# Dilated-window attention, spatial gating and memory attention with output projection and normalisation

A Trainium2 kernel in Tile, and a series of changes to it. Each change is traced through the code, then its result is given.

Projection passes leave queries, keys, values, gates and side branches in DRAM tiles; an attention loop and an output projection with residual and normalisation follow. In the projections, F32 operands are split into a high and a low F32R part, and three matmuls per pair accumulate in PSUM. The attention is a software pipeline: `slot(n)` runs `stage1` up to 17 groups ahead, `exps` one group ahead, `transposes` for group n and `pv` for group n - 1. During the last 31 slots `Output.beside` loads and splits output weights into slots of SBUF tags as the attention gives them up, and `run` then works through 16 row blocks. Tracked tile dependences supply the semaphores, and inside `tc.manual_schedule` PE, ACT and DVE keep the order of the code.

## The inputs

The reference program's inputs, by name, type and shape:

~~~text
x: float32 [1, 4096, 1024]
mem: float32 [1, 256, 1024]
norm_g: float32 [1, 1024]
mem_norm_g: float32 [1, 1024]
w_in: float32 [1, 1024, 4608]
sg_ln_g: float32 [1, 512]
sg_ln_b: float32 [1, 512]
sg_w: float32 [1, 8, 128, 128]
sg_b: float32 [1, 8, 128]
w_mem_kv: float32 [1, 1024, 1024]
w_out: float32 [1, 1536, 1024]
rel_bias: float32 [32, 8]
final_norm_g: float32 [1024]
~~~

## The kernel

This version passes the check below. Parts that the changes do not touch are left out, as marked.

~~~python
import math
from contextlib import ExitStack
import numpy as np
import concourse.bass as bass
import concourse.tile as tile
from concourse import mybir
from concourse.masks import make_identity
F32 = mybir.dt.float32
F32R = mybir.dt.float32r
AF = mybir.ActivationFunctionType
ALU = mybir.AluOpType
AX = mybir.AxisListType
PSUM = bass.MemoryType.PSUM
DRAM = bass.MemoryType.DRAM
S = 4096
D = 1024
KT = 8
P = 128
TT = 512
NT = S // TT
NR = 16
NI = 256
HI = 128
NH = 8
HD = 64
CFG = (1, 4, 16)
EPS = 1e-6
NEG = -1e30
RL = 384
def f(ap):
    return ap.bitcast(F32)
def sig(t, r4):
    return t.rearrange("p (u a b i) -> p a u i b", a=4, b=4, i=4)[:, r4]
def nat(t, r4):
    return t.rearrange("p (u i b a) -> p a u i b", a=4, b=4, i=4)[:, r4]
class Builder:
    def __init__(self, ctx, tc, a):
        self.ctx, self.tc, self.nc, self.a = ctx, tc, tc.nc, a
        nc = self.nc
        self.const = ctx.enter_context(tc.tile_pool(name="const", bufs=1))
        self.dram = ctx.enter_context(tc.tile_pool(name="dram", bufs=1, space=DRAM))
        c = self.const
        self.ident = c.tile([P, P], F32, name="ident")
        make_identity(nc, self.ident)
        self.mhalf = c.tile([P, 8], F32, name="mhalf")
        nc.gpsimd.memset(self.mhalf, -1.0)
        nc.scalar.activation(self.mhalf, self.mhalf, AF.Copy, scale=0.5)
        self.g_in = c.tile([P, KT], F32, name="g_in")
        nc.sync.dma_start(self.g_in, a["norm_gT"])
        self.g_q = c.tile([P, KT], F32, name="g_q")
        nc.vector.tensor_scalar_mul(self.g_q, self.g_in, HD ** -0.5)
        self.g_mem = c.tile([P, KT], F32, name="g_mem")
        nc.sync.dma_start(self.g_mem, a["mem_norm_gT"])
        self.rs_x = c.tile([P, S // P], F32, name="rs_x")
        self.rs_m = c.tile([P, 2], F32, name="rs_m")
        def dt(name, shape):
            t = self.dram.tile(shape, F32, name=name)
            setattr(self, name, t)
        dt("qH", [512, S])
        dt("qL", [512, S])
        dt("kH", [512, S])
        dt("kL", [512, S])
        dt("v1", [S, NH * 2 * HD])
        dt("v4", [S, NH * 2 * HD])
        dt("vF", [S, NH * HD])
        dt("rD", [1, S])
        dt("rM", [1, 256])
        dt("ysg", [S, 512])
        dt("ymT", [512, S])
        dt("GT", [512, S])
        dt("oH", [512, S])
        dt("oL", [512, S])
        dt("lD", [NH, S])
        dt("iD", [NH, S])
        dt("rowD", [3, NH, RL])
        dt("tabD", [NH, P, 3 * 256])
    def after(self, inst, prev):
        if prev is not None:
            self.tc.add_manual_dep(inst.ins, prev.ins.name, mybir.DependencyInfo(mybir.DependencyClass.NoSync, mybir.DependencyReason.DATA),
                                   reason="order")
    def rsqrt(self, out, ss, n, pool):
        nc = self.nc
        w = ss.shape[1]
        t = pool.tile([P, 8], F32, name="rsq_t", tag="rsq_t", bufs=2)
        nc.vector.tensor_scalar(t[:, :w], ss, 1.0 / n, EPS, ALU.mult, ALU.add)
        nc.gpsimd.tensor_tensor(out, t[:, :w], self.mhalf[:, :w], ALU.pow)
    def bias_tables(self, p, pp):
        nc, a = self.nc, self.a
        rb = p.tile([33, NH], F32, name="rb", bufs=1)
        nc.sync.dma_start(rb[:32], a["rel_bias"])
        nc.gpsimd.memset(rb[32:33], NEG)
        for c in range(3):
            oh = p.tile([33, RL], F32, name="oh", bufs=2)
            nc.sync.dma_start(oh, a["onehot"][:, c, :])
            yield
            ps = pp.tile([P, 512], F32, name="btps", tag="misc", bufs=1)
            nc.tensor.matmul(ps[:NH, :RL], rb, oh, start=True, stop=True)
            rows = p.tile([NH, RL], F32, name="rows", bufs=2)
# ... lines 99 to 101 left out
        for i in range(3 * NH + 2):
            yield
            if i < 3 * NH:
                c, h = divmod(i, NH)
                raws[i] = p.tile([P, 256], F32, name="btraw", bufs=3)
                src = self.rowD[c, h]
                nc.sync.dma_start(raws[i], bass.AP(src.tensor, src.offset, [[1, P], [1, 256]]))
            if i >= 2:
                c, h = divmod(i - 2, NH)
                nr = NR // CFG[c]
                tab = p.tile([P, 256], F32, name="bttab", bufs=2)
# ... lines 113 to 123 left out
    def load_w_kt(self, i, src, g, kt):
        nc = self.nc
        pool = self.px if i == 0 else self.pw
        raw = self.px.tile([P, 512], F32, name="raw", tag="raw", bufs=5)
        nc.sync.dma_start(raw, src[kt * P:(kt + 1) * P, :])
        h = pool.tile([P, 512], F32R, name="wh", tag="wh%d" % i, bufs=8)
        lo = pool.tile([P, 512], F32R, name="wl", tag="wl%d" % i, bufs=8)
        nc.scalar.activation(h, raw, AF.Copy, scale=g[:, kt:kt + 1])
        nc.vector.scalar_tensor_tensor(lo, raw, g[:, kt:kt + 1], f(h), ALU.mult, ALU.subtract)
        return h, lo
    def load_w(self, i, src, g):
        hl = [self.load_w_kt(i, src, g, kt) for kt in range(KT)]
        return [x[0] for x in hl], [x[1] for x in hl]
    def w_in(self, c):
        return self.a["w_in"][:, c:c + 512]
    def load_x_kt(self, src, kt, n=TT):
        nc = self.nc
        raw = self.px.tile([P, 512], F32, name="raw", tag="raw", bufs=5)
        nc.sync.dma_start(raw[:, :n], src[kt * P:(kt + 1) * P, :])
        h = self.px.tile([P, TT], F32R, name="xh", tag="xh", bufs=10)
        lo = self.px.tile([P, TT], F32R, name="xl", tag="xl", bufs=10)
        nc.scalar.copy(h[:, :n], raw[:, :n])
        nc.vector.tensor_sub(lo[:, :n], raw[:, :n], f(h[:, :n]))
        return h, lo
    def load_x(self, src, n=TT):
        hl = [self.load_x_kt(src, kt, n) for kt in range(KT)]
        return [x[0] for x in hl], [x[1] for x in hl]
    def mm3(self, out, pairs):
        nc = self.nc
        n = len(pairs)
        for i, ((lh, ll), (rh, rl)) in enumerate(pairs):
            nc.tensor.matmul(out, lh, rh, start=i == 0, stop=False)
            nc.tensor.matmul(out, lh, rl, start=False, stop=False)
            nc.tensor.matmul(out, ll, rh, start=False, stop=i == n - 1)
    def proj_T(self, ps, W, X, cb, n=TT):
        c = slice(cb * P, (cb + 1) * P)
        self.mm3(ps[:, :n], [((W[0][k][:, c], W[1][k][:, c]), (X[0][k][:, :n], X[1][k][:, :n])) for k in range(KT)])
    def proj_N(self, ps, W, X, st):
        c = slice(st * P, (st + 1) * P)
        self.mm3(ps, [((X[0][k][:, c], X[1][k][:, c]), (W[0][k], W[1][k])) for k in range(KT)])
    def split(self, pool, src, shape, tag, bufs, scale=None):
        nc = self.nc
        h = pool.tile(shape, F32R, name=tag + "h", tag=tag + "h", bufs=bufs)
        lo = pool.tile(shape, F32R, name=tag + "l", tag=tag + "l", bufs=bufs)
        nc.scalar.copy(h, src)
        nc.vector.tensor_sub(lo, src, f(h))
        return h, lo
    def proj_T_outer(self, pss, W, X, cbs, mid=None):
        for k in range(KT):
            for ps, cb in zip(pss, cbs):
                c = slice(cb * P, (cb + 1) * P)
                for i, (l, r) in enumerate(((W[0][k][:, c], X[0][k]), (W[0][k][:, c], X[1][k]), (W[1][k][:, c], X[0][k]))):
                    self.nc.tensor.matmul(ps, l, r, start=k == 0 and i == 0, stop=k == KT - 1 and i == 2,
                                          skip_group_check=True)
    def pass_a(self):
        nc, tc, a = self.nc, self.tc, self.a
        with tc.tile_pool(name="pa", bufs=2, reuse_waits="tile") as p, \
                tc.tile_pool(name="ppa", bufs=2, space=PSUM, reuse_waits="tile") as pp:
            def acc():
                return pp.tile([P, 512], F32, name="acc", tag="acc", bufs=7)
            def values(T, X, rs):
                for j in range(4):
                    ps = acc()
                    self.proj_N(ps, self.Wv, X, j)
                    t = p.tile([P, TT], F32, name="t")
                    nc.vector.tensor_scalar_mul(t, ps, rs[:, j:j + 1])
                    vt = p.tile([P, NH, 2, HD], F32R, name="vt")
# ... lines 191 to 196 left out
                    for u in range(2):
                        U = 8 * T + 2 * j + u
# ... lines 199 to 203 left out
            def mem_rstd():
                ss = p.tile([P, 4], F32, name="ss")
                for j in range(2):
                    self.sumsq(p, ss, j, a["mem"][j * P:(j + 1) * P, :])
                self.rsqrt(self.rs_m, ss[:, :2], D, p)
            bt = self.bias_tables(p, pp)
            for T in range(NT):
# ... lines 211 to 215 left out
                else:
                    X = self.load_x(xs)
                ss = p.tile([P, 4], F32, name="ss")
# ... lines 219 to 227 left out
                rsb = self.bcast(p, pp.tile([P, 512], F32, name="pr", tag="misc", bufs=1), rs, 4)
# ... lines 229 to 232 left out
                rsn = p.tile([1, TT], F32, name="rsn")
# ... lines 234 to 239 left out
                for W, done, dh, dl in ((Wq, pq, self.qH, self.qL), (Wk, pk, self.kH, self.kL)):
                    for cb in range(4):
# ... lines 242 to 246 left out
                        t = p.tile([P, TT], F32, name="t")
# ... lines 248 to 262 left out
    def sumsq(self, p, ss, j, src):
        xn = p.tile([P, D], F32, name="xn")
        self.nc.sync.dma_start(xn, src)
        self.nc.scalar.activation(xn, xn, AF.Square, accum_out=ss[:, j:j + 1])
    def bcast(self, p, pr, rs, n):
        for j in range(n):
            self.nc.tensor.matmul(pr[:, j * P:(j + 1) * P], rs[:, j:j + 1].broadcast_to([P, P]), self.ident,
                                  start=True, stop=True)
        rsb = p.tile([P, TT], F32, name="rsb", bufs=2)
        self.nc.scalar.copy(rsb[:, :n * P], pr[:, :n * P])
        return rsb
    def pass_b(self):
        nc, tc, a = self.nc, self.tc, self.a
        w_in = a["w_in"]
        with tc.tile_pool(name="pb", bufs=1, reuse_waits="tile") as p, tc.tile_pool(name="ppb", bufs=2, space=PSUM, reuse_waits="tile") as pp:
            rsn = p.tile([P, S // P], F32, name="rsn")
            nc.sync.dma_start(rsn, self.rD.rearrange("a (c p) -> p (a c)", p=P), allow_slow_non_contiguous=True)
            raw = p.tile([P, 8, P], F32, name="sgraw", tag="u")
            nc.sync.dma_start(raw, a["sg_wT"])
            sw = self.split(p, raw, [P, 8, P], "sgw", 1)
            sgb = p.tile([P, 8], F32, name="sgb")
            nc.sync.dma_start(sgb, a["sg_bT"])
            lng = p.tile([P, 512], F32, name="lng")
            nc.sync.dma_start(lng, a["sg_ln_g"].broadcast_to([P, 512]))
            lnb = p.tile([P, 512], F32, name="lnb")
            nc.sync.dma_start(lnb, a["sg_ln_b"].broadcast_to([P, 512]))
            W = {0: self.Wvv}
            for T in range(NT):
                X = self.load_x(a["xT"][:, T * TT:(T + 1) * TT])
                vvh = p.tile([P, 4, 512], F32R, name="vvh")
                vvl = p.tile([P, 4, 512], F32R, name="vvl")
                u = p.tile([P, 4, 512], F32, name="u", tag="u")
                for j in range(4):
                    rs = rsn[:, 4 * T + j:4 * T + j + 1]
                    ps = pp.tile([P, 512], F32, name="acc", tag="acc", bufs=4)
                    self.proj_N(ps, W[0], X, j)
                    t = p.tile([P, 512], F32, name="t", tag="t1", bufs=3)
                    nc.scalar.activation(t, ps, AF.Gelu_apprx_tanh, scale=rs)
                    st = p.tile([P, 6], F32, name="st", bufs=2)
                    nc.vector.bn_stats(st, t)
                    mv = p.tile([P, 2], F32, name="mv", bufs=2)
                    nc.vector.bn_aggr(mv, st)
                    rv = p.tile([P, 1], F32, name="rv", bufs=2)
# ... lines 306 to 315 left out
                for j in range(4):
                    rs = rsn[:, 4 * T + j:4 * T + j + 1]
                    ps = pp.tile([P, 512], F32, name="acc", tag="acc", bufs=4)
                    self.proj_N(ps, W[1], X, j)
                    nc.scalar.activation(u[:, j, :], ps, AF.Gelu_apprx_tanh, scale=rs)
                for j in range(4):
                    rs = rsn[:, 4 * T + j:4 * T + j + 1]
                    ps = pp.tile([P, 512], F32, name="acc", tag="acc", bufs=4)
                    self.proj_N(ps, W[2], X, j)
                    t = p.tile([P, 512], F32, name="t", tag="t1", bufs=3)
                    nc.scalar.activation(t, ps, AF.Silu, scale=rs)
                    nc.vector.tensor_mul(u[:, j, :], u[:, j, :], t)
                for g in range(8):
                    if g % 2 == 0:
                        pm = pp.tile([P, 2, 256], F32, name="pm", bufs=2)
# ... lines 331 to 335 left out
    def pass_c(self, env):
        nc, tc, a = self.nc, self.tc, self.a
        sc = 128 ** -0.5
        with tc.tile_pool(name="pc", bufs=1, reuse_waits="tile") as p, \
                tc.tile_pool(name="ppc", bufs=2, space=PSUM, reuse_waits="tile") as pp:
            kmh = p.tile([P, 4, 256], F32R, name="kmh")
            kml = p.tile([P, 4, 256], F32R, name="kml")
            vmh = p.tile([P, 2, 512], F32R, name="vmh")
            vml = p.tile([P, 2, 512], F32R, name="vml")
            def block(W, X, cb, rsb):
                ps = pp.tile([P, 512], F32, name="acc", tag="acc", bufs=3)
                self.proj_T(ps, W, X, cb)
                t = p.tile([P, TT], F32, name="t", bufs=2)
                nc.vector.tensor_mul(t, ps, rsb)
                return t
            def scores(m, q):
                prs = []
                for s2 in range(2):
                    ps = pp.tile([P, 2, 256], F32, name="s", tag="s", bufs=2)
# ... lines 355 to 357 left out
                    mx = p.tile([P, 2], F32, name="mx", bufs=2)
                    nc.vector.tensor_reduce(mx, ps, AX.X, ALU.max)
                    nc.vector.tensor_scalar_mul(mx, mx, -sc)
                    pr = p.tile([P, 2, 256], F32, name="pr", bufs=3)
                    l = p.tile([P, 2], F32, name="l", bufs=2)
# ... lines 363 to 370 left out
            def transposes(prs):
                pts = []
                for mt in range(2):
                    pt = pp.tile([P, 512], F32, name="pt", tag="pt", bufs=2)
                    for s in range(4):
                        nc.tensor.transpose(pt[:, s * P:(s + 1) * P], prs[s // 2][:, s % 2, mt * P:(mt + 1) * P], self.ident)
                    pts.append(self.split(p, pt, [P, 512], "pt", 2))
                return pts
            def values(m, pts, sil, ts_):
                rows = slice(m * P, (m + 1) * P)
                om = pp.tile([P, 512], F32, name="om", bufs=1)
                self.mm3(om, [((vmh[:, mt, rows], vml[:, mt, rows]), pts[mt]) for mt in range(2)])
                y = p.tile([P, TT], F32, name="y", bufs=2)
                nc.vector.tensor_mul(y, om, sil)
                nc.sync.dma_start(self.ymT[rows, ts_], y)
            def acc(m=0):
                return pp.tile([P, 512], F32, name="acc", tag="acc", bufs=3)
            X = self.load_x(a["memT"], 256)
# ... lines 389 to 398 left out
            W = self.load_w(0, a["w_kv"][:, 512:1024], self.g_mem)
            rsb = self.bcast(p, acc(), rs, 2)
            for m in range(4):
                t = p.tile([P, TT], F32, name="t", bufs=2)
# ... lines 403 to 405 left out
            for j in range(2):
                ps = acc()
                self.proj_N(ps, W, X, j)
                t = p.tile([P, TT], F32, name="t", bufs=2)
# ... lines 410 to 414 left out
            for T in range(NT):
                ts_ = slice(T * TT, (T + 1) * TT)
                X = self.load_x(a["xT"][:, ts_])
                rsb = p.tile([P, TT], F32, name="rsb", bufs=2)
                nc.sync.dma_start(rsb, self.rD[:, ts_].broadcast_to([P, TT]))
                for m in range(4):
# ... lines 421 to 425 left out
                    sil = p.tile([P, TT], F32, name="sil", bufs=3)
# ... lines 427 to 438 left out
    def pass_g(self, env):
        nc, a = self.nc, self.a
        X = self.load_x(a["xT"][:, :TT])
        for T in range(NT):
            ts_ = slice(T * TT, (T + 1) * TT)
            p, hl = None, []
            for m in range(4):
                if p is not env["p"]:
                    p = env["p"]
                    rsb = p.tile([P, TT], F32, name="rsb", bufs=2)
                    nc.sync.dma_start(rsb, self.rD[:, ts_].broadcast_to([P, TT]))
                if T < NT - 1:
                    ps = env["acc"](m)
                    self.proj_T(ps, self.Wga, X, m)
                else:
                    if m == 0:
                        pss = [env["acc"](i) for i in range(4)]
                        self.proj_T_outer(pss, self.Wga, X, range(4))
                        yield
                    ps = pss[m]
                if T < NT - 1 and m >= 2:
                    for kt in ((0, 1), range(2, KT))[m - 2]:
                        hl.append(self.load_x_kt(a["xT"][:, (T + 1) * TT:(T + 2) * TT], kt))
                t = p.tile([P, TT], F32, name="t", bufs=env["t"])
                nc.vector.tensor_mul(t, ps, rsb)
                nc.scalar.activation(t, t, AF.Silu)
                nc.sync.dma_start(self.GT[m * P:(m + 1) * P, ts_], t)
                yield
            X = [x[0] for x in hl], [x[1] for x in hl]
    def attention(self, gates, env, right):
        nc, tc, a = self.nc, self.tc, self.a
        LAG = 5
        units = [(h, half) for h in range(NH) for half in range(2)]
        with tc.tile_pool(name="te", bufs=1, reuse_waits="tile") as te, \
                tc.tile_pool(name="atp", bufs=2, space=PSUM, reuse_waits="tile") as pp, \
                tc.tile_pool(name="atd", bufs=2, space=DRAM) as pd, ExitStack() as late, ExitStack() as mid:
            tl = tm = None
            st = {}
            self.last_pe = self.last_dve = None
            def groups(half):
                out = []
                for c, d in enumerate(CFG):
                    nr = NR // d
                    w = P // nr
# ... lines 483 to 498 left out
            def alloc_unit(u):
                h, half = units[u]
                e = {}
                if half == 0:
                    p = (te, tl)[h % 2]
                    e["k"] = p.tile([P, S], F32R, name="k")
                    e["tab"] = p.tile([P, 3, 256], F32, name="tab")
# ... lines 506 to 508 left out
                e["qhh"] = p.tile([P, S // 2], F32R, name="qhh")
                e["ql"] = p.tile([P, S // 2], F32R, name="ql")[:HD]
                e["mcol"] = te.tile([P, 48], F32, name="mcol", bufs=2)
# ... lines 512 to 514 left out
            def alloc_out(u):
                e = st[u]
                e["lcol"] = tl.tile([P, 48], F32, name="lcol", bufs=2)
                if u:
                    e["oacc"] = tl.tile([P, S // 2], F32, name="oacc", bufs=2)
                nc.gpsimd.memset(e["oacc"], 0.0)
            def load_unit(u):
# ... lines 522 to 525 left out
                L = [(e["qhh"][:HD], self.qH[hs, qs]), (e["qhh"][HD:], self.qH[hs, qs]), (e["ql"], self.qL[hs, qs])]
# ... lines 527 to 532 left out
            def stage1(u, gi, b2):
                e = st[u]
                half = units[u][1]
                G = e["groups"][gi]
                c, d, nr, w = G["c"], G["d"], G["nr"], G["w"]
                if b2 == 0:
                    n_ = max(B["n"] for B in G["blks"])
                    nb = (13 + LAG) // 3
                    e["ring"][gi] = te.tile([P, 4, n_], F32, name="ring", tag="ring%d" % n_, bufs=nb if n_ < 256 else 13 + LAG - nb)
                ring = e["ring"][gi]
                ps = pp.tile([P, 2, 256], F32, name="s", tag="s", bufs=3)
                for b1 in range(2):
                    B = G["blks"][2 * b2 + b1]
# ... lines 546 to 557 left out
                for b1 in range(2):
                    bi = 2 * b2 + b1
                    B = G["blks"][bi]
# ... lines 561 to 569 left out
            def dram4(dr):
                return bass.AP(dr.tensor, dr.offset, [[4, P], [512, 4], [1, 4]])
            def gather(e, col, tag, XQ):
                ps = pp.tile([P, 512], F32, name="x", tag="s" if tag == "m" else "pt", bufs=3)
                nc.tensor.transpose(ps[:16, :P], col[:, 0:16], self.ident)
                p = te if tag == "m" else tl
                rows = p.tile([16, P], F32, name="rows", tag=tag + "rows", bufs=2)
                nc.vector.tensor_copy(rows, ps[:16, :P])
                dr = pd.tile([2, 2048], F32, name=tag + "D", tag=tag + "D")
# ... lines 579 to 581 left out
                t2 = p.tile([P, 2, 16], F32, name="t2", tag=tag + "t2", bufs=2)
                XQ.dma_start(t2, dr.rearrange("c (i r) -> i c r", r=16))
                return t2
            def max_1(u):
                st[u]["t2"] = gather(st[u], st[u]["mcol"], "m", nc.sync)
            def max_2(u):
                e = st[u]
                t = te.tile([P, 16], F32, name="tx", bufs=2)
                self.after(nc.vector.tensor_max(t, e["mcol"][:, 32:48], e["t2"][:, 1, :]), self.last_dve)
                nc.vector.tensor_max(t, t, e["t2"][:, 0, :])
                negm = te.tile([P, 48], F32, name="negm", bufs=2)
                nc.vector.tensor_scalar_mul(negm[:, 32:48], t, -1.0)
                dr = pd.tile([2048], F32, name="nmD")
                XQ = nc.sync
                XQ.dma_start(dr.rearrange("(i r) -> i r", r=16), negm[:, 32:48])
                rows = te.tile([16, P], F32, name="nrows", bufs=2)
# ... lines 598 to 601 left out
            def max_3(u):
                e = st[u]
                ps = pp.tile([P, 512], F32, name="x", tag="s", bufs=3)
                self.after(nc.tensor.transpose(ps[:, :16], e["nrows"], self.ident[:16, :16]), self.last_pe)
                nc.vector.tensor_copy(e["negm"][:, 0:16], ps[:, :16])
            def load_v(u, gi):
                e = st[u]
                h, half = units[u]
                G = e["groups"][gi]
                d, nr, w, blks = G["d"], G["nr"], G["w"], G["blks"]
                if G["c"] < 2:
                    vt = te.tile([P, 5, P], F32R, name="vt", bufs=4)
# ... lines 614 to 616 left out
                    def ld(part, n, U, t, cnt):
                        if d == 4:
                            off = self.v4.offset + (blks[0]["cls"] * 1024 + U * 64) * 1024 + h * P
                            nc.sync.dma_start(f(vt[part:part + n, t:t + cnt, :]),
                                              bass.AP(self.v4.tensor, off, [[1024, n], [P * 1024, cnt], [1, P]]))
                        else:
                            off = self.v1.offset + U * 64 * 1024 + h * P
                            nc.sync.dma_start(f(vt[part:part + n, t:t + cnt, :]),
                                              bass.AP(self.v1.tensor, off, [[1024, n], [P * 1024, cnt], [1, P]]))
# ... lines 626 to 634 left out
                    def src(i, n, j0):
                        return bass.AP(self.vF.tensor, self.vF.offset + ((4 * G["g"] + j0) * NI + i) * 512 + h * HD,
                                       [[512, n], [2 * NI * 512, 2], [1, HD]])
# ... lines 638 to 644 left out
            def exps(u, gi, b2):
                e = st[u]
                G = e["groups"][gi]
# ... lines 648 to 652 left out
                elif u + gi:
                    e["p", gi] = tm.tile([P, 4, 256], F32, name="p", bufs=3)
# ... lines 655 to 657 left out
                for bi in (2 * b2, 2 * b2 + 1):
                    n = G["blks"][bi]["n"]
                    ix = slice(G["cols"][bi], G["cols"][bi] + 1)
                    nc.scalar.activation(pt_[:, bi, :n], ring[:, bi, :n], AF.Exp, bias=e["negm"][:, ix], scale=1.0,
                                         accum_out=e["lcol"][:, ix])
            def transposes(u, gi, b2):
                e = st[u]
                half = units[u][1]
                G = e["groups"][gi]
                c, blks = G["c"], G["blks"]
# ... lines 668 to 670 left out
                def part(bi, which):
                    B = blks[bi]
                    if c < 2:
                        return pt_[:, bi, :P] if which == 0 else pt_[:, bi, B["n"] - P:B["n"]]
                    return pt_[:, 192 * bi + 64 * (bi % 2):192 * bi + 64 * (bi % 2) + P]
                if c < 2:
                    if b2 == 0:
                        e["pt", gi] = (tm.tile([P, 4, 2, P], F32R, name="ph", bufs=2),
                                       tm.tile([P, 4, 2, P], F32R, name="pl", bufs=2))
                    ph, pl = e["pt", gi]
                    pt = pp.tile([P, 4, P], F32, name="pt", bufs=3)
                    for b1 in range(2):
                        for wh in range(2):
                            self.last_pe = nc.tensor.transpose(pt[:, 2 * b1 + wh, :], part(2 * b2 + b1, wh), self.ident)
                    hv = ph[:, 2 * b2:2 * b2 + 2].rearrange("p a b q -> p (a b) q")
                    lv = pl[:, 2 * b2:2 * b2 + 2].rearrange("p a b q -> p (a b) q")
                    if b2 and 12 * u + gi >= n1 - 15:
                        nc.vector.tensor_copy(hv, pt)
                    else:
                        nc.scalar.copy(hv, pt)
                    nc.vector.tensor_sub(lv, pt, f(hv))
                else:
                    if b2 == 0:
                        pf = tm.tile([P, 4, P], F32, name="pf", bufs=1)
                        pt = pp.tile([P, 4, P], F32, name="pt", bufs=3)
# ... lines 696 to 699 left out
                    else:
                        pq = tm.tile([P, 2, P], F32, name="pq", bufs=1)
                        pt = pp.tile([P, 4, P], F32, name="pt", bufs=3)
# ... lines 703 to 708 left out
            def pv(u, gi):
                e = st[u]
                G = e["groups"][gi]
                c, blks, g = G["c"], G["blks"], G["g"]
                o = pp.tile([P, 512], F32, name="o", bufs=2)
# ... lines 714 to 743 left out
            def finish(u):
                e = st.pop(u)
                h, half = units[u]
                XQ = nc.gpsimd if u < len(units) - 2 else nc.sync
# ... lines 748 to 751 left out
                t = tl.tile([P, 16], F32, name="tl", bufs=2)
# ... lines 753 to 757 left out
            def next_unit(u):
                alloc_unit(u)
                pend.extend(load_unit(u))
            def step1(a1, b2):
                u, gi = divmod(a1, 12)
                if gi == 4 and b2 == 0 and 0 < u < len(units) - 1:
                    next_unit(u + 1)
                if pend:
                    pend.pop(0)()
                stage1(u, gi, b2)
                if gi == 11 and b2 == 1:
                    max_1(u)
            def slot(n, fill):
                if 0 <= n + 3 < n1:
                    load_v(*divmod(n + 3, 12))
                s1 = [(self.a1 + b2 // 2, b2 % 2) for b2 in range(4)]
                if self.a1 < n + 12 + LAG and n not in (1, 4):
                    s1 = s1[:2], s1[2:]
                else:
                    s1 = s1[:1], s1[1:2]
                for b2 in range(2):
                    if 0 <= n < n1:
                        transposes(*divmod(n, 12), b2)
                    m2, m3 = n + LAG - 1, n + 1
                    if b2 == 1 and 12 <= m2 < n1 and m2 % 12 == 0:
                        max_2(m2 // 12)
                    if b2 == 0 and 12 <= m3 < n1 and m3 % 12 == 0:
                        max_3(m3 // 12)
                    for a1, b in s1[b2]:
                        if a1 < n1:
                            step1(a1, b)
                            self.a1 = a1 + b
                    if 0 <= n + 1 < n1:
                        exps(*divmod(n + 1, 12), b2)
                    fill()
                if 0 <= n - 1 < n1:
                    u, gi = divmod(n - 1, 12)
                    pv(u, gi)
                    if gi == 11:
                        finish(u)
            ET = mybir.EngineType
            with tc.manual_schedule(engines={ET.PE, ET.Activation, ET.DVE}):
                with tc.tile_pool(name="pg", bufs=2, reuse_waits="tile") as pg:
                    env["p"], env["t"] = pg, 3
                    env["acc"] = lambda m: pp.tile([P, 512], F32, name="acc", tag="pt", bufs=3) if m < 3 else \
                        pp.tile([P, 512], F32, name="acc", tag="o", bufs=2)
                    done = 0
                    for i, _ in enumerate(gates):
# ... lines 806 to 819 left out
                        if i == 26:
                            right.close()
                            tl = late.enter_context(tc.tile_pool(name="tl", bufs=1, side="right", reuse_waits="tile"))
                            st[0]["oacc"] = tl.tile([P, S // 2], F32, name="oacc", bufs=2)
                            next_unit(1)
                            while pend:
                                pend.pop(0)()
                            load_v(0, 0)
            with tc.manual_schedule(engines={ET.PE, ET.Activation, ET.DVE}):
                self.a1 = 12
                tm = mid.enter_context(tc.tile_pool(name="tm", bufs=1, side="right", reuse_waits="tile"))
                self.nz = 0
                st[0]["p", 0] = tm.tile([P, 4, 256], F32, name="p", bufs=3)
                self.vz = [tm.tile([P, 9, HD], F32, name="vz%d" % i) for i in range(2)]
                self.hz = [tm.tile([P, 2, P], F32, name="hz%d" % i) for i in range(2)]
                for t in self.vz + self.hz:
                    nc.gpsimd.memset(t, 0.0)
                load_v(0, 1)
                out = Output(self, te, tl, pp, late, mid)
                for n in range(-1, n1 + 2):
                    slot(n, out.fill)
                    out.beside(n - n1)
                out.run(a["out"])
LOAD_W = [-29, -28, -27, -26, -23, -22, -21, -20, -17, -16, -13, -12, -10, -9, -7, -6, -5, -4, -3, -1]
SPLIT_W = [-27, -26, -25, -24, -21, -20, -16, -14, -13, -11, -10, -8, -7, -5, -4, -2, -1, 0, 1]
class Output:
    def __init__(self, b, te, tl, pp, late, mid):
        self.b, self.nc, self.a = b, b.nc, b.a
        self.te, self.tl, self.pp, self.late, self.mid = te, tl, pp, late, mid
        self.W = [([None] * 12, [None] * 12) for _ in range(2)]
        self.filler = iter(())
        self.Y = [[None] * 2 for _ in range(3)]
    def weights(self, i):
        kt, cg = self.todo[i]
        raw = self.raw[i % 4]
        self.b.after(self.nc.sync.dma_start(raw, self.a["w_out"][kt * P:(kt + 1) * P, cg * 512:(cg + 1) * 512]), self.b.last_dve)
    def split_w(self, i, fast=False):
        nc = self.nc
        kt, cg = self.todo[i]
        h, lo = self.W[cg][0][kt], self.W[cg][1][kt] = next(self.place)
        raw = self.raw[i % 4]
        if fast:
            nc.scalar.copy(h, raw)
            nc.vector.tensor_sub(lo, raw, f(h))
        else:
            nc.gpsimd.tensor_copy(h, raw)
            nc.gpsimd.tensor_sub(lo, raw, f(h))
    def places(self):
        te = self.te
        def several(tag, n):
            t = te.tile([P, 2 * n, 512], F32R, name="w" + tag, tag=tag)
            for i in range(n):
                yield t[:, 2 * i], t[:, 2 * i + 1]
        yield from several("k", 4)
        yield from several("ql", 2)
        for _ in range(12):
            t = te.tile([P, 2, 512], F32R, name="wring", tag="ring256", bufs=12)
            yield t[:, 0], t[:, 1]
        for _ in range(3):
            yield [te.tile([P, 512], F32R, name="wr", tag="ring192", bufs=6) for _ in range(2)]
        yield [te.tile([P, 512], F32R, name="wv", tag="vt", bufs=4) for _ in range(2)]
        for i in range(2):
            t = self.p.tile([P, 2, 512], F32R, name="wp%d" % i)
            yield t[:, 0], t[:, 1]
    def beside(self, n):
        te, tl = self.te, self.tl
        if n < -29:
            return
        if n == -29:
            self.place = self.places()
            raw = te.tile([P, 4, 512], F32, name="raw", tag="qhh")
            self.raw = [raw[:, i] for i in range(4)]
            self.todo = [(kt, cg) for rg in (1, 2, 0) for cg in range(2) for kt in range(4 * rg, 4 * rg + 4)]
        if n in LOAD_W:
            self.weights(LOAD_W.index(n))
        if n in SPLIT_W:
            self.split_w(SPLIT_W.index(n))
        if n == -16:
            k = tl.tile([P, 2, 4, 512], F32R, name="sg", tag="k")
            self.sg = [k[:, i] for i in range(2)]
            self.mm = [tl.tile([P, 4, 512], F32R, name="mm" + t, tag=t) for t in ("qhh", "ql")]
            self.sgn = [p.tile([P, 512], F32, name="sgn", tag="tab") for p in (te, tl)]
            self.load_sg(0)
            ym = f(self.sg[1]).rearrange("p (i a) b -> p i (a b)", i=4)
            self.ym = [ym[:, i].rearrange("p (b t) -> p b t", t=NI) for i in range(2)]
            self.load_mm(0)
        if n == -14:
            self.prep_sg(0)
            self.load_sg(1)
            self.accs = [self.pp.tile([P, 512], F32, name="acc", tag="s", bufs=3) for _ in range(3)]
            self.filler = self.partial()
        if n == -12:
            self.prep_mm(0)
        if n == -8:
            self.inv_l(0)
            self.aa = [tl.tile([P, 4, 512], F32R, name="aa", tag="oacc", bufs=2)]
        if n == -6:
            self.att = []
            for i, t in enumerate((self.mm[1], self.sg[1])):
                t = f(t).rearrange("p j (b t) -> p j b t", t=NI)
                self.att.append([t[:, j] for j in range(4)])
                self.load_att(0, self.att[i], slice(2 * i, 2 * i + 2))
        if n in (-4, -3):
            i = n + 4
            if i == 0:
                self.sc = [te.tile([P, 2, NI], F32, name="sc", tag="ring192", bufs=6) for _ in range(2)]
            self.prep_att(0, self.att[i], slice(2 * i, 2 * i + 2), self.sc, self.nc.vector)
    def partial(self):
        for rg in (1, 2):
            for i in (0, 2, 1):
                yield from self.mms(self.accs[i], 0, i // 2, i % 2, (rg,))
    def fill(self):
        for _ in range(2):
            m = next(self.filler, None)
            if m:
                m()
    def inv_l(self, half):
        nc, b = self.nc, self.b
        lt = self.tl.tile([P, P], F32, name="lt", bufs=1)
        l, i = [x.rearrange("h (a t) -> h a t", t=P)[:, 16 * half:16 * half + 16, :] for x in (b.lD, b.iD)]
        nc.sync.dma_start(lt, l)
        nc.vector.reciprocal(lt, lt)
        nc.sync.dma_start(i, lt)
    def load_sg(self, r):
        ysr = self.b.ysg.rearrange("(r i) d -> r i d", r=NR)
        for hf in range(2):
            self.nc.sync.dma_start(self.sgn[hf], ysr[r, hf * P:(hf + 1) * P, :])
    def prep_sg(self, r):
        nc = self.nc
        t = self.sg[r % 2].rearrange("p (s a) (b t) -> p s (a b) t", s=2, t=NI)
        for c2 in range(2):
            ps = self.pp.tile([P, 2, NI], F32, name="tp", tag="pt", bufs=3)
            for c1 in range(2):
                for hf in range(2):
                    cb = 2 * c2 + c1
                    nc.tensor.transpose(ps[:, c1, hf * P:(hf + 1) * P], self.sgn[hf][:, cb * P:(cb + 1) * P], self.b.ident)
            h, lo = t[:, 0, 2 * c2:2 * c2 + 2], t[:, 1, 2 * c2:2 * c2 + 2]
            nc.scalar.copy(h, ps)
            nc.vector.tensor_sub(lo, ps, f(h))
        self.Y[1][r % 2] = t[:, 0], t[:, 1]
    def load_mm(self, r):
        for i in range(2):
            self.nc.sync.dma_start(self.ym[i], self.cols(self.b.ymT, r)[:, 2 * i:2 * i + 2])
    def cols(self, t, r):
        return t[:, r * NI:(r + 1) * NI].rearrange("(b p) t -> p b t", p=P)
    def prep_mm(self, r):
        t = self.mm[r % 2].rearrange("p (s a) (b t) -> p s (a b) t", s=2, t=NI)
        for i in range(2):
            h, lo = t[:, 0, 2 * i:2 * i + 2], t[:, 1, 2 * i:2 * i + 2]
            self.nc.scalar.copy(h, self.ym[i])
            self.nc.vector.tensor_sub(lo, self.ym[i], f(h))
        self.Y[2][r % 2] = t[:, 0], t[:, 1]
    def load_att(self, r, at, bs=slice(0, 4)):
        nc, b = self.nc, self.b
        oh, ol, gt, lv = at
        n = bs.stop - bs.start
        for e in range(2):
            src = bass.AP(b.iD.tensor, b.iD.offset + (2 * bs.start + e) * S + r * NI, [[0, HD], [2 * S, n], [1, NI]])
            nc.sync.dma_start(lv[e * HD:(e + 1) * HD], src)
        for t, src in ((gt, b.GT), (oh, b.oH), (ol, b.oL)):
            nc.sync.dma_start(t, self.cols(src, r)[:, bs])
    def prep_att(self, r, at, bs=slice(0, 4), sc=None, nc_mul=None):
        nc = self.nc
        oh, ol, gt, lv = at
        g, o = sc or (gt, oh)
        (nc_mul or nc.gpsimd).tensor_mul(g, gt, lv)
        nc.vector.tensor_add(o, oh, ol)
        nc.vector.tensor_mul(o, o, g)
        t = self.aa[r % 2].rearrange("p (s a) (b t) -> p s (a b) t", s=2, t=NI)
        nc.scalar.copy(t[:, 0, bs], o)
        nc.vector.tensor_sub(t[:, 1, bs], o, f(t[:, 0, bs]))
        self.Y[0][r % 2] = t[:, 0], t[:, 1]
    def mms(self, ps, r, hf, cg, rgs):
        nc = self.nc
        ts_ = slice(hf * P, (hf + 1) * P)
        wh, wl = self.W[cg]
        for rg in rgs:
            yh, yl = self.Y[rg][r % 2]
            for k in range(4):
                kt = 4 * rg + k
                for i, (l, w) in enumerate(((yh, wh), (yh, wl), (yl, wh))):
                    yield lambda l=l[:, k, ts_], w=w[kt], a=rg == 1 and k + i == 0, o=rg == 0 and k == 3 and i == 2: \
                        nc.tensor.matmul(ps, l, w, start=a, stop=o, skip_group_check=True)
    def load_xt(self, r, hf):
        self.xt[hf] = self.p.tile([P, D], F32, name="xt", bufs=2)
        self.nc.sync.dma_start(self.xt[hf], self.a["x"].rearrange("(r i) d -> r i d", r=NR)[r, hf * P:(hf + 1) * P, :])
    def resid(self, ps, hf, cg):
        x = self.xt[hf][:, cg * 512:(cg + 1) * 512]
        self.nc.vector.tensor_add(x, ps, x)
        if cg == 0:
            self.ss[hf] = self.p.tile([P, 2], F32, name="ss", bufs=2)
        junk = self.pp.tile([P, 512], F32, name="junk", tag="o", bufs=2)
        self.nc.scalar.activation(junk, x, AF.Square, accum_out=self.ss[hf][:, cg:cg + 1])
    def norm(self, out, r, hf):
        nc, p, xt = self.nc, self.p, self.xt[hf]
        ss = p.tile([P, 1], F32, name="st", bufs=2)
        nc.vector.tensor_add(ss, self.ss[hf][:, 0:1], self.ss[hf][:, 1:2])
        rs = p.tile([P, 1], F32, name="rs", bufs=2)
        self.b.rsqrt(rs, ss, D, p)
        nc.vector.scalar_tensor_tensor(xt, xt, rs, self.fg, ALU.mult, ALU.mult)
        nc.sync.dma_start(out.rearrange("(r i) d -> r i d", r=NR)[r, hf * P:(hf + 1) * P, :], xt)
        if r < NR - 1:
            self.load_xt(r + 1, hf)
    def run(self, out):
        nc, te, tl = self.nc, self.te, self.tl
        self.mid.close()
        self.p = self.late.enter_context(self.b.tc.tile_pool(name="p3", bufs=1, side="right", reuse_waits="tile"))
        for i in range(20, 23):
            self.weights(i)
        self.split_w(19, True)
        self.weights(23)
        self.aa.append(tl.tile([P, 4, 512], F32R, name="aa", tag="oacc", bufs=2))
        self.ym = [te.tile([P, 2, NI], F32, name="ym", tag="vt", bufs=4) for _ in range(2)]
        self.fg = self.p.tile([P, D], F32, name="fg")
        nc.sync.dma_start(self.fg, self.a["final_g"].broadcast_to([P, D]))
        self.xt, self.ss = [None, None], [None, None]
        for hf in range(2):
            self.load_xt(0, hf)
        for m in self.filler:
            m()
        self.load_mm(1)
        for i in range(20, 24):
            self.split_w(i, True)
        def att():
            return [self.p.tile([P, 4, NI], F32, name=n) for n in ("oh", "ol", "gt", "lv")]
        at = att()
        self.load_att(1, at)
        for r in range(NR):
            for i in range(4):
                hf, cg = divmod(i, 2)
                if r == 0 and i < 3:
                    ps, rgs = self.accs[i], (0,)
                else:
                    ps, rgs = self.pp.tile([P, 512], F32, name="acc", tag="s", bufs=3), (1, 2, 0)
                for m in self.mms(ps, r, hf, cg, rgs):
                    m()
                self.resid(ps, hf, cg)
                if i == 0 and r < NR - 1:
                    self.prep_sg(r + 1)
                    self.prep_mm(r + 1)
                    if r < NR - 2:
                        self.load_sg(r + 2)
                        self.load_mm(r + 2)
                    if r == 2:
                        self.inv_l(1)
                if i == 1:
                    self.norm(out, r, 0)
                    if r < NR - 1:
                        self.prep_att(r + 1, at)
                        if r < NR - 2:
                            at = att()
                            self.load_att(r + 2, at)
            self.norm(out, r, 1)
def build(tc, a, phases="ABCT3", dump=None):
    with ExitStack() as ctx:
        b = Builder(ctx, tc, a)
        with ExitStack() as right:
            b.px = right.enter_context(tc.tile_pool(name="px", bufs=2, side="right", reuse_waits="tile"))
            env = {}
            with tc.tile_pool(name="pw", bufs=2, reuse_waits="tile") as b.pw:
# ... lines 1080 to 1088 left out
def t5_bucket(rel):
    half = 16
    max_exact = half // 2
    ret = (rel > 0).astype(np.int32) * half
    n = np.abs(rel)
    large = max_exact + (np.log(np.maximum(n, 1).astype(np.float32) / max_exact)
                         / math.log(1024 / max_exact) * (half - max_exact)).astype(np.int32)
    large = np.minimum(large, half - 1)
    return (ret + np.where(n < max_exact, n, large)).astype(np.int32)
def onehot():
    o = np.zeros((33, 3, RL), np.float32)
    for c, d in enumerate(CFG):
        rel = 191 - np.arange(RL)
        ok = np.abs(rel) <= 64
        bk = np.where(ok, t5_bucket(rel * d), 32)
        o[bk, c, np.arange(RL)] = 1.0
    return o
# ... lines 1106 to 1129 left out
_OUT_SHAPE = (S, D)
def kernel(**inputs):
# ... lines 1132 to 1136 left out
    for name, arr in arrs.items():
        arrays[f"in_{name}"] = arr
        a[name] = nc.dram_tensor(f"in_{name}", arr.shape, mybir.dt.from_np(arr.dtype), kind="ExternalInput").ap()
    a["out"] = nc.dram_tensor("out_y", _OUT_SHAPE, F32, kind="ExternalOutput").ap()
# ... lines 1141 to 1145 left out
~~~

## The check

Each version is built for the chip and then run in the instruction-level simulator with its race detector on. The run must end, and the outputs must be finite and agree with the reference within bounds. A version can fail by a data race (a PSUM bank conflict among them), a semaphore race, a deadlock, NaN or inf, wrong values, a read of memory that it has not written, or a refusal by the build. The simulator fills memory that was never written with NaN and refuses most reads of bytes that still belong to an earlier tile. Tile gives a tile its slot at its first write; tiles of one tag take their slots in the order in which the code first writes them, while other ready work may be reordered; a deadlock over slots is found when the kernel is built.

## Change 1, to the kernel above

~~~diff
--- before.py
+++ after.py
@@ -462,7 +462,7 @@
                 t = p.tile([P, TT], F32, name="t", bufs=env["t"])
                 nc.vector.tensor_mul(t, ps, rsb)
                 nc.scalar.activation(t, t, AF.Silu)
-                nc.sync.dma_start(self.GT[m * P:(m + 1) * P, ts_], t)
+                (nc.scalar if T == NT - 1 else nc.sync).dma_start(self.GT[m * P:(m + 1) * P, ts_], t)
                 yield
             X = [x[0] for x in hl], [x[1] for x in hl]
     def attention(self, gates, env, right):
@@ -675,8 +675,8 @@
                     return pt_[:, 192 * bi + 64 * (bi % 2):192 * bi + 64 * (bi % 2) + P]
                 if c < 2:
                     if b2 == 0:
-                        e["pt", gi] = (tm.tile([P, 4, 2, P], F32R, name="ph", bufs=2),
-                                       tm.tile([P, 4, 2, P], F32R, name="pl", bufs=2))
+                        ph = e.pop("ph", None) or tm.tile([P, 4, 2, P], F32R, name="ph", bufs=2)
+                        e["pt", gi] = (ph, tm.tile([P, 4, 2, P], F32R, name="pl", bufs=2))
                     ph, pl = e["pt", gi]
                     pt = pp.tile([P, 4, P], F32, name="pt", bufs=3)
                     for b1 in range(2):
~~~

The last gate tile's `GT` stores are issued from `nc.scalar` rather than `nc.sync`, and `transposes` takes its `ph` tile from `e.pop("ph", None)` when an entry exists, allocating one otherwise. Two things are to be checked: whether each `GT` store follows the Silu that writes `t` and precedes the `load_att` reads, and whether every group with `c < 2` gets its own `ph` tile.

`nc.scalar.activation(t, t, AF.Silu)` writes `t`, and for T = 7 the store that reads `t` is issued from the same engine. Issue order alone would not do. `t` is a tracked tile, so the store waits for the Silu to complete, whichever queue issues it. `GT` is a tracked DRAM tile, and `load_att` first reads it at n = -6, so each `load_att` read waits for the stores of the columns it reads to complete. Each store is a plain F32 copy, which ACT may issue.

In `transposes`, `ph` is bound under `c < 2` and `b2 == 0`. `e.pop("ph", None)` removes any entry as it returns it, so an entry serves one group; with None, `or` calls `tm.tile` afresh. `slot(n)` runs `transposes` for n before `pv` for n - 1, and `pv` for n - 2 was called one slot earlier. Two live tiles meet `bufs=2`, and every group writes its own.

Verdict: it passes the check.

Result: the version passed the check.

## Change 2, on top of change 1

~~~diff
--- before.py
+++ after.py
@@ -453,7 +453,15 @@
                 else:
                     if m == 0:
                         pss = [env["acc"](i) for i in range(4)]
-                        self.proj_T_outer(pss, self.Wga, X, range(4))
+                        for k in range(KT):
+                            for cb, ps in enumerate(pss):
+                                w = self.Wga[0][k][:, cb * P:(cb + 1) * P]
+                                for i in range(2):
+                                    nc.tensor.matmul(ps, w, X[i][k], start=k + i == 0, stop=False, skip_group_check=True)
+                        for cb, ps in enumerate(pss):
+                            for k in range(KT):
+                                nc.tensor.matmul(ps, self.Wga[1][k][:, cb * P:(cb + 1) * P], X[0][k], start=False, stop=k == KT - 1,
+                                                 skip_group_check=True)
                         yield
                     ps = pss[m]
                 if T < NT - 1 and m >= 2:
@@ -829,6 +837,7 @@
                 self.a1 = 12
                 tm = mid.enter_context(tc.tile_pool(name="tm", bufs=1, side="right", reuse_waits="tile"))
                 self.nz = 0
+                st[0]["ph"] = tm.tile([P, 4, 2, P], F32R, name="ph", bufs=2)
                 st[0]["p", 0] = tm.tile([P, 4, 256], F32, name="p", bufs=3)
                 self.vz = [tm.tile([P, 9, HD], F32, name="vz%d" % i) for i in range(2)]
                 self.hz = [tm.tile([P, 2, P], F32, name="hz%d" % i) for i in range(2)]
@@ -840,7 +849,7 @@
                     slot(n, out.fill)
                     out.beside(n - n1)
                 out.run(a["out"])
-LOAD_W = [-29, -28, -27, -26, -23, -22, -21, -20, -17, -16, -13, -12, -10, -9, -7, -6, -5, -4, -3, -1]
+LOAD_W = [-29, -28, -27, -26, -23, -22, -21, -20, -17, -16, -13, -12, -10, -9, -7, -6, -5, -4, -3, -1, 0, 1, -1, 0]
 SPLIT_W = [-27, -26, -25, -24, -21, -20, -16, -14, -13, -11, -10, -8, -7, -5, -4, -2, -1, 0, 1]
 class Output:
     def __init__(self, b, te, tl, pp, late, mid):
@@ -851,6 +860,8 @@
         self.Y = [[None] * 2 for _ in range(3)]
     def weights(self, i):
         kt, cg = self.todo[i]
+        if i >= 22:
+            self.raw[i % 4] = self.te.tile([P, 512], F32, name="raw", tag="vt", bufs=4)
         raw = self.raw[i % 4]
         self.b.after(self.nc.sync.dma_start(raw, self.a["w_out"][kt * P:(kt + 1) * P, cg * 512:(cg + 1) * 512]), self.b.last_dve)
     def split_w(self, i, fast=False):
@@ -890,8 +901,9 @@
             raw = te.tile([P, 4, 512], F32, name="raw", tag="qhh")
             self.raw = [raw[:, i] for i in range(4)]
             self.todo = [(kt, cg) for rg in (1, 2, 0) for cg in range(2) for kt in range(4 * rg, 4 * rg + 4)]
-        if n in LOAD_W:
-            self.weights(LOAD_W.index(n))
+        for i in range(24):
+            if LOAD_W[i] == n:
+                self.weights(i)
         if n in SPLIT_W:
             self.split_w(SPLIT_W.index(n))
         if n == -16:
@@ -910,8 +922,11 @@
             self.filler = self.partial()
         if n == -12:
             self.prep_mm(0)
+        if n == -10:
+            self.load_l(0)
+        if n == -7:
+            self.inv_l(0)
         if n == -8:
-            self.inv_l(0)
             self.aa = [tl.tile([P, 4, 512], F32R, name="aa", tag="oacc", bufs=2)]
         if n == -6:
             self.att = []
@@ -919,11 +934,12 @@
                 t = f(t).rearrange("p j (b t) -> p j b t", t=NI)
                 self.att.append([t[:, j] for j in range(4)])
                 self.load_att(0, self.att[i], slice(2 * i, 2 * i + 2))
-        if n in (-4, -3):
-            i = n + 4
-            if i == 0:
-                self.sc = [te.tile([P, 2, NI], F32, name="sc", tag="ring192", bufs=6) for _ in range(2)]
-            self.prep_att(0, self.att[i], slice(2 * i, 2 * i + 2), self.sc, self.nc.vector)
+        if n == -4:
+            sc = [te.tile([P, 2, NI], F32, name="sc", tag="ring192", bufs=6) for _ in range(2)]
+            self.prep = [self.prep_att(0, self.att[i], slice(2 * i, 2 * i + 2), sc, self.nc.vector) for i in range(2)]
+        for i in range(2):
+            if n in (i - 4, i - 3):
+                next(self.prep[i], None)
     def partial(self):
         for rg in (1, 2):
             for i in (0, 2, 1):
@@ -934,12 +950,13 @@
             if m:
                 m()
     def inv_l(self, half):
-        nc, b = self.nc, self.b
-        lt = self.tl.tile([P, P], F32, name="lt", bufs=1)
-        l, i = [x.rearrange("h (a t) -> h a t", t=P)[:, 16 * half:16 * half + 16, :] for x in (b.lD, b.iD)]
-        nc.sync.dma_start(lt, l)
-        nc.vector.reciprocal(lt, lt)
-        nc.sync.dma_start(i, lt)
+        self.nc.vector.reciprocal(self.lt, self.lt)
+        self.nc.sync.dma_start(self.half_l(self.b.iD, half), self.lt)
+    def load_l(self, half):
+        self.lt = self.tl.tile([P, P], F32, name="lt", bufs=1)
+        self.nc.sync.dma_start(self.lt, self.half_l(self.b.lD, half))
+    def half_l(self, t, half):
+        return t.rearrange("h (a t) -> h a t", t=P)[:, 16 * half:16 * half + 16, :]
     def load_sg(self, r):
         ysr = self.b.ysg.rearrange("(r i) d -> r i d", r=NR)
         for hf in range(2):
@@ -985,6 +1002,7 @@
         (nc_mul or nc.gpsimd).tensor_mul(g, gt, lv)
         nc.vector.tensor_add(o, oh, ol)
         nc.vector.tensor_mul(o, o, g)
+        yield
         t = self.aa[r % 2].rearrange("p (s a) (b t) -> p s (a b) t", s=2, t=NI)
         nc.scalar.copy(t[:, 0, bs], o)
         nc.vector.tensor_sub(t[:, 1, bs], o, f(t[:, 0, bs]))
@@ -1024,10 +1042,7 @@
         nc, te, tl = self.nc, self.te, self.tl
         self.mid.close()
         self.p = self.late.enter_context(self.b.tc.tile_pool(name="p3", bufs=1, side="right", reuse_waits="tile"))
-        for i in range(20, 23):
-            self.weights(i)
         self.split_w(19, True)
-        self.weights(23)
         self.aa.append(tl.tile([P, 4, 512], F32R, name="aa", tag="oacc", bufs=2))
         self.ym = [te.tile([P, 2, NI], F32, name="ym", tag="vt", bufs=4) for _ in range(2)]
         self.fg = self.p.tile([P, D], F32, name="fg")
@@ -1061,11 +1076,13 @@
                         self.load_sg(r + 2)
                         self.load_mm(r + 2)
                     if r == 2:
+                        self.load_l(1)
                         self.inv_l(1)
                 if i == 1:
                     self.norm(out, r, 0)
                     if r < NR - 1:
-                        self.prep_att(r + 1, at)
+                        for _ in self.prep_att(r + 1, at):
+                            pass
                         if r < NR - 2:
                             at = att()
                             self.load_att(r + 2, at)
~~~

The last gate projection is reordered, `ph` is allocated early, the last four weight loads, `load_l` and `inv_l` are rescheduled, and `prep_att` becomes a generator. Two things are to be checked: whether `split_w(18)` and `split_w(19)` read the `raw` entries into which their own weights were loaded, and whether the four `vt` slots serve `raw`, `ym` and `wv` in first-write order.

`weights(22)` at n = -1 and `weights(23)` at n = 0 rebind `self.raw[i % 4]`, entries 2 and 3, to new `vt` tiles. Weight 18 was loaded into the old entry 2 at n = -3, weight 19 into the old entry 3 at n = -1. `split_w(18)` at n = 1 and `split_w(19, True)` in `run` therefore split weights 22 and 23. That is a fault of values, but slots are settled when the kernel is built, before any value exists.

Tag `vt` has `bufs=4`. After the attention's own `vt` tiles its first writes are two `raw`, two `ym` by `self.load_mm(1)`, then two `wv`; 4 + 2 + 12 + 3 = 21 places precede `wv`, so `split_w(21, True)` gets it. The first four tiles fill the tag, and `nc.scalar.copy(h, raw)` waits for a slot. The `raw` tiles are still to be read by `split_w(22, True)` and `split_w(23, True)`, the `ym` tiles by `prep_mm`. All of these copy on ACT, which `tc.manual_schedule` keeps behind the waiting copy. No holder can release, and the build deadlocks.

Verdict: it deadlocks.

Result: the version deadlocked.

~~~text
DeadlockException: Deadlock detected!
Tile wv_24815 (needed by I-24817, InstTensorCopy from kernel.py::873) is waiting for a slot of tag 'vt' of pool 'te' (bufs=4); all of that tag's slots are held by raw_24729, raw_24766, ym_24789, ym_24790.
Tile xt_24895 (needed by I-24896, InstDMACopy from kernel.py::1023) is waiting for a slot of tag 'xt' (without tag= or offset=, a tile's tag is its name) of pool 'p3' (bufs=2); all of that tag's slots are held by xt_24793, xt_24795.
Tile gt_24904 (needed by I-24908, InstDMACopy from kernel.py::997) is waiting for a slot of tag 'gt' (without tag= or offset=, a tile's tag is its name) of pool 'p3' (bufs=1); all of that tag's slots are held by gt_24827.
[cut]
~~~

## Change 3, to the kernel above

~~~diff
--- before.py
+++ after.py
@@ -453,7 +453,15 @@
                 else:
                     if m == 0:
                         pss = [env["acc"](i) for i in range(4)]
-                        self.proj_T_outer(pss, self.Wga, X, range(4))
+                        for k in range(KT):
+                            for cb, ps in enumerate(pss):
+                                w = self.Wga[0][k][:, cb * P:(cb + 1) * P]
+                                for i in range(2):
+                                    nc.tensor.matmul(ps, w, X[i][k], start=k + i == 0, stop=False, skip_group_check=True)
+                        for cb, ps in enumerate(pss):
+                            for k in range(KT):
+                                nc.tensor.matmul(ps, self.Wga[1][k][:, cb * P:(cb + 1) * P], X[0][k], start=False, stop=k == KT - 1,
+                                                 skip_group_check=True)
                         yield
                     ps = pss[m]
                 if T < NT - 1 and m >= 2:
@@ -829,6 +837,7 @@
                 self.a1 = 12
                 tm = mid.enter_context(tc.tile_pool(name="tm", bufs=1, side="right", reuse_waits="tile"))
                 self.nz = 0
+                st[0]["ph"] = tm.tile([P, 4, 2, P], F32R, name="ph", bufs=2)
                 st[0]["p", 0] = tm.tile([P, 4, 256], F32, name="p", bufs=3)
                 self.vz = [tm.tile([P, 9, HD], F32, name="vz%d" % i) for i in range(2)]
                 self.hz = [tm.tile([P, 2, P], F32, name="hz%d" % i) for i in range(2)]
~~~

The last gate tile's projection issues all products with the high weights first and those with the low weights afterwards, and a `ph` tile is requested early into `st[0]["ph"]`. Two things are to be checked: whether each of the four `pss` accumulators is started once and receives every product before it is read, and whether the early `ph` tile leaves `transposes` the slots it needs.

Each of the four `pss` tiles is `[P, 512]` F32, a whole 2 KiB bank. In the first loop `start=k + i == 0` is true once per `cb`. The Trainium skill's page "PSUM — Partial Sum Buffer" says that such a matmul clears the bits of its own bank only, so no start disturbs another sum. Each `ps` receives 16 products of `self.Wga[0]` with `X[0]` and `X[1]`, then 8 of `self.Wga[1]` with `X[0]`; `stop` falls on the 24th. All 96 matmuls stand before the `yield`, and `nc.vector.tensor_mul(t, ps, rsb)` after it waits for them. The sums are complete when read.

`st[0]["ph"]` is requested under tag `ph` with `bufs=2`. `transposes` requests its own `ph`, stores it in `e["pt", gi]` and writes `hv`, a view of that tile and not of the early one. A slot is given at the first write, so the bare request takes none. `slot(n)` calls `transposes` for n before `pv` for n - 1, so two live tiles have two slots.

Verdict: it passes the check.

Result: the version passed the check.

## Change 4, on top of change 3

~~~diff
--- before.py
+++ after.py
@@ -470,7 +470,7 @@
                 t = p.tile([P, TT], F32, name="t", bufs=env["t"])
                 nc.vector.tensor_mul(t, ps, rsb)
                 nc.scalar.activation(t, t, AF.Silu)
-                nc.sync.dma_start(self.GT[m * P:(m + 1) * P, ts_], t)
+                (nc.scalar if T == NT - 1 else nc.sync).dma_start(self.GT[m * P:(m + 1) * P, ts_], t)
                 yield
             X = [x[0] for x in hl], [x[1] for x in hl]
     def attention(self, gates, env, right):
@@ -683,8 +683,8 @@
                     return pt_[:, 192 * bi + 64 * (bi % 2):192 * bi + 64 * (bi % 2) + P]
                 if c < 2:
                     if b2 == 0:
-                        e["pt", gi] = (tm.tile([P, 4, 2, P], F32R, name="ph", bufs=2),
-                                       tm.tile([P, 4, 2, P], F32R, name="pl", bufs=2))
+                        ph = e.pop("ph", None) or tm.tile([P, 4, 2, P], F32R, name="ph", bufs=2)
+                        e["pt", gi] = (ph, tm.tile([P, 4, 2, P], F32R, name="pl", bufs=2))
                     ph, pl = e["pt", gi]
                     pt = pp.tile([P, 4, P], F32, name="pt", bufs=3)
                     for b1 in range(2):
@@ -849,7 +849,7 @@
                     slot(n, out.fill)
                     out.beside(n - n1)
                 out.run(a["out"])
-LOAD_W = [-29, -28, -27, -26, -23, -22, -21, -20, -17, -16, -13, -12, -10, -9, -7, -6, -5, -4, -3, -1]
+LOAD_W = [-29, -28, -27, -26, -23, -22, -21, -20, -17, -16, -13, -12, -10, -9, -7, -6, -5, -4, -3, -1, 0, 1, -1, 0]
 SPLIT_W = [-27, -26, -25, -24, -21, -20, -16, -14, -13, -11, -10, -8, -7, -5, -4, -2, -1, 0, 1]
 class Output:
     def __init__(self, b, te, tl, pp, late, mid):
@@ -860,13 +860,15 @@
         self.Y = [[None] * 2 for _ in range(3)]
     def weights(self, i):
         kt, cg = self.todo[i]
-        raw = self.raw[i % 4]
+        if i >= 22:
+            self.raw.append(self.te.tile([P, 512], F32, name="raw", tag="vt", bufs=4))
+        raw = self.raw[i]
         self.b.after(self.nc.sync.dma_start(raw, self.a["w_out"][kt * P:(kt + 1) * P, cg * 512:(cg + 1) * 512]), self.b.last_dve)
     def split_w(self, i, fast=False):
         nc = self.nc
         kt, cg = self.todo[i]
         h, lo = self.W[cg][0][kt], self.W[cg][1][kt] = next(self.place)
-        raw = self.raw[i % 4]
+        raw = self.raw[i]
         if fast:
             nc.scalar.copy(h, raw)
             nc.vector.tensor_sub(lo, raw, f(h))
@@ -897,10 +899,11 @@
         if n == -29:
             self.place = self.places()
             raw = te.tile([P, 4, 512], F32, name="raw", tag="qhh")
-            self.raw = [raw[:, i] for i in range(4)]
+            self.raw = [raw[:, i % 4] for i in range(22)]
             self.todo = [(kt, cg) for rg in (1, 2, 0) for cg in range(2) for kt in range(4 * rg, 4 * rg + 4)]
-        if n in LOAD_W:
-            self.weights(LOAD_W.index(n))
+        for i in range(24):
+            if LOAD_W[i] == n:
+                self.weights(i)
         if n in SPLIT_W:
             self.split_w(SPLIT_W.index(n))
         if n == -16:
@@ -919,8 +922,11 @@
             self.filler = self.partial()
         if n == -12:
             self.prep_mm(0)
+        if n == -10:
+            self.load_l(0)
+        if n == -7:
+            self.inv_l(0)
         if n == -8:
-            self.inv_l(0)
             self.aa = [tl.tile([P, 4, 512], F32R, name="aa", tag="oacc", bufs=2)]
         if n == -6:
             self.att = []
@@ -928,11 +934,12 @@
                 t = f(t).rearrange("p j (b t) -> p j b t", t=NI)
                 self.att.append([t[:, j] for j in range(4)])
                 self.load_att(0, self.att[i], slice(2 * i, 2 * i + 2))
-        if n in (-4, -3):
-            i = n + 4
-            if i == 0:
-                self.sc = [te.tile([P, 2, NI], F32, name="sc", tag="ring192", bufs=6) for _ in range(2)]
-            self.prep_att(0, self.att[i], slice(2 * i, 2 * i + 2), self.sc, self.nc.vector)
+        if n == -4:
+            sc = [te.tile([P, 2, NI], F32, name="sc", tag="ring192", bufs=6) for _ in range(2)]
+            self.prep = [self.prep_att(0, self.att[i], slice(2 * i, 2 * i + 2), sc, self.nc.vector) for i in range(2)]
+        for i in range(2):
+            if n in (i - 4, i - 3):
+                next(self.prep[i], None)
     def partial(self):
         for rg in (1, 2):
             for i in (0, 2, 1):
@@ -943,12 +950,13 @@
             if m:
                 m()
     def inv_l(self, half):
-        nc, b = self.nc, self.b
-        lt = self.tl.tile([P, P], F32, name="lt", bufs=1)
-        l, i = [x.rearrange("h (a t) -> h a t", t=P)[:, 16 * half:16 * half + 16, :] for x in (b.lD, b.iD)]
-        nc.sync.dma_start(lt, l)
-        nc.vector.reciprocal(lt, lt)
-        nc.sync.dma_start(i, lt)
+        self.nc.vector.reciprocal(self.lt, self.lt)
+        self.nc.sync.dma_start(self.half_l(self.b.iD, half), self.lt)
+    def load_l(self, half):
+        self.lt = self.tl.tile([P, P], F32, name="lt", bufs=1)
+        self.nc.sync.dma_start(self.lt, self.half_l(self.b.lD, half))
+    def half_l(self, t, half):
+        return t.rearrange("h (a t) -> h a t", t=P)[:, 16 * half:16 * half + 16, :]
     def load_sg(self, r):
         ysr = self.b.ysg.rearrange("(r i) d -> r i d", r=NR)
         for hf in range(2):
@@ -994,6 +1002,7 @@
         (nc_mul or nc.gpsimd).tensor_mul(g, gt, lv)
         nc.vector.tensor_add(o, oh, ol)
         nc.vector.tensor_mul(o, o, g)
+        yield
         t = self.aa[r % 2].rearrange("p (s a) (b t) -> p s (a b) t", s=2, t=NI)
         nc.scalar.copy(t[:, 0, bs], o)
         nc.vector.tensor_sub(t[:, 1, bs], o, f(t[:, 0, bs]))
@@ -1033,12 +1042,8 @@
         nc, te, tl = self.nc, self.te, self.tl
         self.mid.close()
         self.p = self.late.enter_context(self.b.tc.tile_pool(name="p3", bufs=1, side="right", reuse_waits="tile"))
-        for i in range(20, 23):
-            self.weights(i)
         self.split_w(19, True)
-        self.weights(23)
         self.aa.append(tl.tile([P, 4, 512], F32R, name="aa", tag="oacc", bufs=2))
-        self.ym = [te.tile([P, 2, NI], F32, name="ym", tag="vt", bufs=4) for _ in range(2)]
         self.fg = self.p.tile([P, D], F32, name="fg")
         nc.sync.dma_start(self.fg, self.a["final_g"].broadcast_to([P, D]))
         self.xt, self.ss = [None, None], [None, None]
@@ -1070,11 +1075,13 @@
                         self.load_sg(r + 2)
                         self.load_mm(r + 2)
                     if r == 2:
+                        self.load_l(1)
                         self.inv_l(1)
                 if i == 1:
                     self.norm(out, r, 0)
                     if r < NR - 1:
-                        self.prep_att(r + 1, at)
+                        for _ in self.prep_att(r + 1, at):
+                            pass
                         if r < NR - 2:
                             at = att()
                             self.load_att(r + 2, at)
~~~

The last `GT` stores move to `nc.scalar`, the early `ph` is used, `raw` gets one entry per weight, late loads and `inv_l` are rescheduled, and `run` no longer reallocates `ym`. Two things are to be checked: whether `raw` and `wv` obtain their `vt` slots without a circular wait, and whether what `load_mm(1)` puts in `self.ym` is intact when `prep_mm(1)` reads it.

`self.raw` holds 22 entries over four `qhh` slices; `weights(22)` at n = -1 and `weights(23)` at n = 0 append entries 22 and 23 in `vt`, and `split_w` reads `self.raw[i]`. After the attention's own tiles, `vt` is first written by these two and then by the two `wv` tiles of `split_w(21, True)`. Four tiles have four slots, so there is no circular wait.

`self.ym` is still the pair set at n = -16: elements 0 to 1023 of the 2048 in `self.sg[1]`. `self.load_mm(1)` in `run` fills them. At r = 0, i = 0, `self.prep_sg(r + 1)` comes first; its `t` is `self.sg[1]`, whose high half `t[:, 0]` is those same 1024 elements. `nc.scalar.copy(h, ps)` overwrites them all before `self.prep_mm(r + 1)` reads `self.ym`. The code order is kept, so nothing races, but `self.Y[2][1]` holds `ysg` data and the rows of r = 1 are wrong. Later in the same branch `self.load_mm(r + 2)` also overwrites the high half of `self.Y[1][1]`, a second fault after the first.

Verdict: it gives wrong values.

Result: the version gave wrong values.

~~~text
output 0 (1, 4096, 1024): relative error 9.473e-01 (under 2e-2 is asked for); farthest at (0, 285, 629): -5.8819780349731445 for 15.055694580078125
~~~
